# A change to a kernel

A Trainium2 kernel in raw Bass. Each change is traced through the code before it is run; then its result is given, and at the end why.

## The inputs

From the reference program:

~~~python
D_MODEL = 1024
BATCH = 1
SEQ = 256
DEPTH = 2
EPS = 1e-6
RET_HEADS = 4
RET_DK = 128
RET_DV = 128
RET_CHUNK = 128
ROPE_BASE = 10000.0
DA_PATTERNS = ((128, 1), (512, 4), (2048, 16))
DA_HEADS_PER_GROUP = 4
DA_HEADS = DA_HEADS_PER_GROUP * len(DA_PATTERNS)
DA_DH = 64
ML_HEADS = 4
ML_DK = 64
ML_DV = 128
ML_CHUNK = 128
ML_CONV = 4
D_FF = 2816
N_EXPERTS = 8
TOP_K = 2
D_FF_EXPERT = 3584
SPLIT_SIZES = (RET_HEADS * RET_DK, RET_HEADS * RET_DK, RET_HEADS * RET_DV, RET_HEADS * RET_DV,
               DA_HEADS * DA_DH, DA_HEADS * DA_DH, DA_HEADS * DA_DH,
               ML_HEADS * ML_DK, ML_HEADS * ML_DK, ML_HEADS * ML_DV, ML_HEADS * ML_DV, ML_HEADS, ML_HEADS,
               D_MODEL, D_MODEL, D_MODEL)
P_IN = sum(SPLIT_SIZES)
kernel_name = 'hybrid_gated_retention_dilattn_mlstm_moe'
_drawn_inputs = setup_inputs
def setup_inputs(seed: int = 0) -> dict:
    key = jax.random.key(seed)
    ks = jax.random.split(key, 24)
    f32 = jnp.float32
    def nrm(k, shape, scale):
        return jax.random.normal(k, shape, f32) * scale
    n_dense = (DEPTH + 1) // 2
    n_moe = DEPTH // 2
    ret_w = RET_HEADS * RET_DV
    da_out = DA_HEADS_PER_GROUP * DA_DH
    ml_w = ML_HEADS * ML_DV
    return {
        'x': nrm(ks[0], (BATCH, SEQ, D_MODEL), 1.0),
        'norm1_w': 1.0 + nrm(ks[1], (DEPTH, D_MODEL), 0.05),
        'w_in': nrm(ks[2], (DEPTH, D_MODEL, P_IN), D_MODEL ** -0.5),
        'ret_norm_w': 1.0 + nrm(ks[3], (DEPTH, ret_w), 0.05),
        'da_q_norm_w': 1.0 + nrm(ks[4], (DEPTH, DA_DH), 0.05),
        'da_k_norm_w': 1.0 + nrm(ks[5], (DEPTH, DA_DH), 0.05),
        'ml_conv_w': nrm(ks[6], (DEPTH, ML_CONV, 2 * ML_HEADS * ML_DK), ML_CONV ** -0.5),
        'ml_i_bias': nrm(ks[7], (DEPTH, ML_HEADS), 0.1),
        'ml_f_bias': jnp.linspace(3.0, 6.0, ML_HEADS, dtype=f32)[None, :] + nrm(ks[8], (DEPTH, ML_HEADS), 0.1),
        'ml_norm_w': 1.0 + nrm(ks[9], (DEPTH, ml_w), 0.05),
        'w_br_ret': nrm(ks[10], (DEPTH, ret_w, D_MODEL), ret_w ** -0.5),
        'w_br_da': nrm(ks[11], (DEPTH, da_out, D_MODEL), da_out ** -0.5),
        'w_br_ml': nrm(ks[12], (DEPTH, ml_w, D_MODEL), ml_w ** -0.5),
        'w_out': nrm(ks[13], (DEPTH, D_MODEL, D_MODEL), D_MODEL ** -0.5),
        'norm2_w': 1.0 + nrm(ks[14], (DEPTH, D_MODEL), 0.05),
        'ffn_w_gate': nrm(ks[15], (n_dense, D_MODEL, D_FF), D_MODEL ** -0.5),
        'ffn_w_up': nrm(ks[16], (n_dense, D_MODEL, D_FF), D_MODEL ** -0.5),
        'ffn_w_down': nrm(ks[17], (n_dense, D_FF, D_MODEL), D_FF ** -0.5),
        'moe_w_router': nrm(ks[18], (n_moe, D_MODEL, N_EXPERTS), D_MODEL ** -0.5),
        'moe_b_router': nrm(ks[19], (n_moe, N_EXPERTS), 0.01),
        'moe_w_gate': nrm(ks[20], (n_moe, N_EXPERTS, D_MODEL, D_FF_EXPERT), D_MODEL ** -0.5),
        'moe_w_up': nrm(ks[21], (n_moe, N_EXPERTS, D_MODEL, D_FF_EXPERT), D_MODEL ** -0.5),
        'moe_w_down': nrm(ks[22], (n_moe, N_EXPERTS, D_FF_EXPERT, D_MODEL), D_FF_EXPERT ** -0.5),
    }
def setup_inputs(seed=0):
    import zlib
    import numpy as np
    out = dict(_drawn_inputs(seed))
    spreads = {}
    factors = {'da_q_norm_w': 7.983, 'da_k_norm_w': 4.295, 'ml_i_bias': 64.0, 'moe_b_router': 3.716}
    for name, (base, spread) in spreads.items():
        noise = np.random.default_rng([zlib.crc32(name.encode()), seed]).standard_normal(out[name].shape)
        drawn = base * np.exp(spread * noise) if base else spread * noise
        out[name] = __import__('jax').numpy.asarray(drawn.astype(out[name].dtype))
    for name, factor in factors.items():
        out[name] = (out[name] * factor).astype(out[name].dtype)
    return out
~~~

## The kernel

This version passes the check below. Parts that the changes do not touch are left out, as marked.

~~~python
from contextlib import ExitStack
import math
import numpy as np
import concourse.bass as bass
from concourse import mybir
F32 = mybir.dt.float32
F32R = mybir.dt.float32r
I32 = mybir.dt.int32
ALU = mybir.AluOpType
ACT = mybir.ActivationFunctionType
AX = mybir.AxisListType.X
P = 128
D = 1024
KD = D // P
S = 256
TT = S // P
DEPTH = 2
# ... lines 18 to 23 left out
MH, MDK, MDV = 4, 64, 128
TAPS = 4
FF = 2816
NE, FE = 8, 3584
C = 512
SLOT = 4 * C
KH = KD // 2
# ... lines 31 to 62 left out
ITEMS = NE + EXTRA
E_LANES = tuple(s % 4 for s in range(4)) + tuple(s % 3 for s in range(6)) + tuple(s % 4 for s in range(E_SLOTS - 10))
E_HEAD, E_PAIR = 10, 2 * ROUND
CAP = P
def _raw_places():
    table, seen, held = {}, [0] * 6, [None] * 6
    for layer in range(DEPTH):
# ... lines 70 to 89 left out
def build(nc, a):
    with ExitStack() as ctx:
# ... lines 92 to 97 left out
        def sem(name):
            return ctx.enter_context(nc.semaphore(name))
# ... lines 100 to 106 left out
        hhi = sb("hhi", [P, KD, S], F32R)
        hlo = sb("hlo", [P, KD, S], F32R)
        ahi = sb("ahi", [P, 4, S], F32R)
        alo = sb("alo", [P, 4, S], F32R)
        w1 = sb("w1", [P, TT * D])
        w2 = sb("w2", [P, GH * BLK])
        w4a = sb("w4a", [P, 4, S + TAPS - 1])
# ... lines 114 to 118 left out
        idx = sb("idx", [P, 12 + ITEMS], I32)
        ps = ctx.enter_context(nc.psum_tensor("ps", [P, 8, 512], F32))
# ... lines 121 to 132 left out
        def par(name, at, n=1):
            return small[:, SMALL[name][0] + at:SMALL[name][0] + at + n]
        zf = z[:, :, :].rearrange("p t n -> p (t n)")
        ident, tri, ones, iota = con("ident"), con("tri"), con("ones"), con("iota")
# ... lines 137 to 140 left out
        def stat(at, n):
            return st[:, at:at + n]
        ss2, rstd2 = stat(0, 2), stat(2, 2)
# ... lines 144 to 153 left out
        lg = stat(252, 16).rearrange("p (t n) -> p t n", t=TT)
        m1 = stat(268, 16).rearrange("p (t n) -> p t n", t=TT)
        m2 = stat(284, 16).rearrange("p (t n) -> p t n", t=TT)
        rt = stat(300, 16).rearrange("p (t n) -> p t n", t=TT)
        v12 = stat(316, 8).rearrange("p (t n) -> p t n", t=TT)
        posx = stat(324, 16).rearrange("p (t n) -> p t n", t=TT)
        slotx, slotg, slott = (stat(c, 2 * TT).rearrange("p (c t) -> p c t", c=2) for c in (356, 360, 366))
        tokf, rest = stat(364, TT), stat(370, TT)
        cnt, big, rank = stat(372, 8), stat(380, 8), stat(388, 8)
        eidf = stat(396, 16)
# ... lines 164 to 171 left out
        w1t = w1[:, :].rearrange("p (t n) -> p t n", t=TT)
# ... lines 173 to 181 left out
        pick = spare[:, at:at + TT * CAP].rearrange("p (t n) -> p t n", t=TT)
        at_decay = CONST["decay"][0]
        rows_of = (w1t, const[:, at_decay:at_decay + TT * D].rearrange("p (t d) -> p t d", t=TT))
        slot_row = [[idx[:, c * TT + t:c * TT + t + 1] for t in range(TT)] for c in range(2)]
        tok_id = [idx[:, 2 * TT + t:2 * TT + t + 1] for t in range(TT)]
        table_row = [[idx[:, 6 + c * TT + t:7 + c * TT + t] for t in range(TT)] for c in range(2)]
        idx_now, idx_all = idx[:, 10:11], idx[:, 12:12 + ITEMS]
# ... lines 189 to 195 stand in the diff
        raw_b = [sem(f"raw_b{i}") for i in range(RING_B)]
        hi_done = sem("hi_done")
        split = sem("split")
        narrow_hi, narrow_lo = sem("narrow_hi"), sem("narrow_lo")
        total_in, mean_ok, root_ok, half_ok = sem("total_in"), sem("mean_ok"), sem("root_ok"), sem("half_ok")
        used = sem("used")
        ident_in, consts_in, x_in, out_done = sem("ident_in"), sem("consts_in"), sem("x_in"), sem("out_done")
        x_more, raw_second = sem("x_more"), sem("raw_second")
        small_in, raw_first, hi_first, lo_first = sem("small_in"), sem("raw_first"), sem("hi_first"), sem("lo_first")
        dve_chain = sem("dve_chain")
        x_rest = sem("x_rest")
        x_half, y_half, tok_ok, table_in = sem("x_half"), sem("y_half"), sem("tok_ok"), sem("table_in")
        rstd_ok, diag_ok, rrow_mm = sem("rstd_ok"), sem("diag_ok"), sem("rrow_mm")
        ht_turned, ht_hi, ht_lo = sem("ht_turned"), sem("ht_hi"), sem("ht_lo")
        yt_turned = sem("yt_turned")
        conv_pad, conv_y, conv_act = (sem(n) for n in ("conv_pad", "conv_y", "conv_act"))
        z8_mm, row_abs, row_exp, row_ln, rows_ok = (
            sem(n) for n in ("z8_mm", "row_abs", "row_exp", "row_ln", "rows_ok"))
        col_t, col_sb, col_exp = sem("col_t"), sem("col_sb"), sem("col_exp")
        z_out, g_out = sem("z_out"), sem("g_out")
        rg_act, mo_act = sem("rg_act"), sem("mo_act")
        rot_step = sem("rot_step")
        rqk_t, rqk_sb, rsc_mm, rsc_sb, rpv_mm, rpv_sq, ro_out = (
            sem(n) for n in ("rqk_t", "rqk_sb", "rsc_mm", "rsc_sb", "rpv_mm", "rpv_sq", "ro_out"))
        dsq, dsum, dn_ok = sem("dsq"), sem("dsum"), sem("dn_ok")
        dqk_t, dqk_sb, dsc_mm, dsc_sb, dexp, dp_t, dp_sb, dpv_mm, dpv_sb = (
            sem(n) for n in ("dqk_t", "dqk_sb", "dsc_mm", "dsc_sb", "dexp", "dp_t", "dp_sb", "dpv_mm", "dpv_sb"))
        dln, dlse, dwt, do_out = sem("dln"), sem("dlse"), sem("dwt"), sem("do_out")
        ml_stored, spread_in, mdw_in, mdw, msc_mm, msc_sb, mpv_mm, mh_sb, msq, mo_out = (
            sem(n) for n in ("ml_stored", "spread_in", "mdw_in", "mdw", "msc_mm", "msc_sb", "mpv_mm", "mh_sb", "msq", "mo_out"))
# ... lines 226 to 231 stand in the diff
            sem(n) for n in ("pick_ok", "gather_mm", "gt_hi", "gt_lo", "y_ok"))
        table_clear, table_zero, table_out, table_rows, slots_ok, tok_stored = (
            sem(n) for n in ("table_clear", "table_zero", "table_out", "table_rows", "slots_ok", "tok_stored"))
        idx_ok, tok_in, rows_filled, rows_out, passed, spread_t, spread_sb, y_part = (
            sem(n) for n in ("idx_ok", "tok_in", "rows_filled", "rows_out", "passed", "spread_t", "spread_sb", "y_part"))
        y_hi, y_lo, scat_mm, slot_in, row_sum = sem("y_hi"), sem("y_lo"), sem("scat_mm"), sem("slot_in"), sem("row_sum")
        pool_chain, late_pick, rest_ok = sem("pool_chain"), sem("late_pick"), sem("rest_ok")
        def number(layer, phase, s, r=0):
            at = layer * (A_SLOTS + F_SLOTS) + (A_SLOTS if phase == "B" else 0) + s
            return r * ROUND + at
        def ordinal(layer, s):
            return layer * F_SLOTS + s
        def lane(layer, phase, s):
# ... lines 245 to 254 left out
        def wait_lo(eng, layer, phase, s, r=0):
            eng.wait_ge(split, number(layer, phase, s, r) + 1)
        def wait_split(eng, layer, phase, s, r=0):
# ... lines 258 to 265 left out
        def hi_of(act, layer, phase, s, r=0):
            act.wait_ge(raw_signal(layer, phase, s), raw_count(layer, phase, s, r))
            if number(layer, phase, s) >= RING_L:
                act.wait_ge(used, number(layer, phase, s, r) + 1 - RING_L)
            n = width(layer, phase, s)
            nc.scalar.activation(whi[:, lane(layer, phase, s), 0:n], raw_slot(layer, phase, s)[:, 0:n],
                                 ACT.Copy).then_inc(hi_done, 1)
        def lo_of(dve, layer, phase, s, r=0):
# ... lines 274 to 284 left out
        def e_hi_of(act, s, r):
# ... lines 286 to 292 left out
            nc.scalar.activation(e_lane(s)[0], ringb[:, s % RING_B, :], ACT.Copy).then_inc(hi_done, 1)
# ... lines 294 to 297 left out
        def wait_used(eng, layer, phase, s, r=0):
# ... lines 299 to 319 left out
        def _(sp):
            def load(layer, phase, s, src, r=0, k=KH):
                wait_split(sp, layer, phase, s, r)
                dst = raw_slot(layer, phase, s)[:, 0:width(layer, phase, s)].rearrange("p (k n) -> p k n", k=k)
                sp.dma_start(dst, src).then_inc(raw_signal(layer, phase, s), 16)
            def part(w, k0, kn, c0, n):
# ... lines 326 to 336 left out
            for layer in range(DEPTH):
                w_in = a["w_in"][layer]
                for h in range(2):
                    if layer == 0 and h == 0:
                        sp.dma_start(raw_slot(0, "A", 0)[:, SLOT // 2:].rearrange("p (k n) -> p k n", n=C),
                                     part(w_in, KH // 2, KH // 2, IN_QK, C)).then_inc(raw_a[0], 16)
# ... lines 343 to 353 left out
                for q in range(2, N_Q):
                    c0, _, n = chunk(q)
# ... lines 356 to 388 left out
                else:
# ... lines 390 to 412 left out
                    with sp.Fori(1, items) as j:
                        load_round(sp.value_load(eid[0:1, bass.ds(j, 1)], min_val=0, max_val=NE - 1), j)
            dst = a["out"].rearrange("b (t p) d -> p (b t) d", p=P)
            for h in range(2):
                for t in range(TT):
                    sp.wait_ge(x_end, 2 * h + t + 1)
                    sp.dma_start(dst[:, t, h * C:(h + 1) * C], x[:, t, h * C:(h + 1) * C]).then_inc(out_done, 16)
# ... lines 420 to 426 stand in the diff
            def split_gates(layer):
                src = par("gates", layer * KD * 8, KD * 8).rearrange("p (k g) -> p k g", g=8)
                if layer == 0:
                    for v in (ghi, glo):
                        pool.tensor_scalar(v[:, :, MH:32], ident[:, 0:32 - MH].unsqueeze(1).to_broadcast(
                            [P, KD, 32 - MH]), 0.0, None, ALU.mult)
# ... lines 433 to 466 left out
            for layer in range(DEPTH):
# ... lines 468 to 475 left out
                if layer == 0:
                    for k in range((ITEMS - NE + 1) // TT):
                        pool.dma_start(out_rows[(NE - 1) * P + k * S:(NE - 1) * P + (k + 1) * S, :],
                                       a["x"].rearrange("b s d -> (b s) d")).then_inc(rows_filled, 16)
                inverse_root(rrs, rss, RDV, root_ok)
                spread_rows(layer)
# ... lines 482 to 488 stand in the diff
            pool.wait_ge(tok_ok, TT)
            pool.dma_start(tok_rows.rearrange("(t p) d -> p t d", p=P), w1t).then_inc(tok_stored, 16)
            links = [0]
            def link(ins):
                links[0] += 1
                ins.then_inc(pool_chain, 1)
                pool.wait_ge(pool_chain, links[0])
# ... lines 496 to 498 left out
            part = root[:, 16:48].rearrange("p (c t n) -> p c t n", c=2, t=TT)
# ... lines 500 to 534 left out
            pool.tensor_copy(idx[:, 6:6 + 2 * TT], slott.rearrange("p c t -> p (c t)")).then_inc(slots_ok, 1)
            link(pool.tensor_scalar(rest[:, 0:1], eidf[:, 14:15], float(CAP), None, ALU.mult))
            link(pool.tensor_tensor(tokf, slotx[:, 1, :], rest[:, 0:1].to_broadcast([P, TT]), ALU.subtract))
            pool.wait_ge(gather_mm, 2)
# ... lines 539 to 553 left out
            pool.wait_ge(rows_filled, (ITEMS - NE + 1) // TT * 16)
# ... lines 555 to 558 left out
            with pool.Fori(0, last) as j:
                wait_then(gather_mm, j * 2 + 2)
                pool.tensor_copy(idx_now, idx[:, bass.ds(j + 13, 1)]).then_inc(idx_ok, 1)
                wait_then(idx_ok, j + 1)
                pool.indirect_dma_start(tok, None, tok_rows, at_rows(idx_now)).then_inc(tok_in, 16)
# ... lines 564 to 566 left out
            wait_then(gather_mm, last * 2 + 2)
# ... lines 568 to 575 left out
        def row(n, k):
            return k if n % 3 == 0 else (k + KH) % KD
        @block.tensor
        def _(pe):
            def mm3(out, lh, ll, rh, rl, start, stop):
                nc.tensor.matmul(out, lh, rh, start=start, stop=False)
                nc.tensor.matmul(out, ll, rh, start=False, stop=False)
                return nc.tensor.matmul(out, lh, rl, start=False, stop=stop)
            def mm(out, l, r, start=True, stop=True):
                return nc.tensor.matmul(out, l, r, start=start, stop=stop)
            def turn(out, src):
                n = src.shape[0]
                return nc.tensor.transpose(out, src, ident[0:n, 0:n])
# ... lines 589 to 610 left out
            def warm(n):
                for _ in range(n):
                    mm(ps[:, 0, 0:P], ident, ident)
            def turn_tokens(src, n, done, banks):
                for b in banks:
                    for kk in range(2):
                        for t in range(TT):
                            m = turn(ps[:, turn_bank(n, b), kk * S + t * P:kk * S + (t + 1) * P],
                                     src[:, t, (2 * b + kk) * P:(2 * b + kk + 1) * P])
                    m.then_inc(done, 1)
# ... lines 621 to 624 left out
            for layer in range(DEPTH):
# ... lines 626 to 834 left out
                for half in range(2):
                    for kh in range(2):
                        if kh == 0:
                            pe.wait_ge(br_out, layer * 6 + 5 + half)
                        product(layer, "A", S_BR + 5 + 2 * half + kh, 0, (2 * (1 - half), 2 * (1 - half) + 1),
                                (hhi, hlo), row(1, KH * kh), kh == 0, kh == 1,
                                mid=(lambda: turn_y(1)) if half == 0 and kh == 0 else None,
                                ready=4 * (3 * layer + 1) + 2 * kh if half == 0 else None)
                        if half == 1 and kh == 0:
# ... lines 844 to 851 stand in the diff
                        for h in range(2):
                            product(0, "B", s + h, r, (0, 1), (hhi, hlo), row(2, KH * h), h == 0, h == 1, n)
                    def f_up(s, i, r=0, n=C):
                        pe.wait_ge(a_ok, i * 2)
                        for h in range(2):
                            product(0, "B", s + h, r, (2, 3), (hhi, hlo), row(2, KH * h), h == 0, h == 1, n)
# ... lines 858 to 904 left out
                    f_last(s + 4, 1, 0, (ahi, alo), 0, 4, True).then_inc(used, 1)
# ... lines 906 to 914 left out
                    for t in range(TT):
                        m = f_last(s + 7, t, 1, (hhi, hlo), KD - kl, kl, False)
                    m.then_inc(used, 1)
                    continue
                pe.wait_ge(narrow_lo, DEPTH + 1)
                for h in range(2):
                    if h == 0:
# ... lines 922 to 953 stand in the diff
                def e_gate(s, n, r, item=None):
                    pe.wait_ge(silu, n + F_TILES)
                    e_product(s, r, 0, item)
# ... lines 957 to 965 left out
                def e_down(s, n, r, h, at=0, first=False, last=False):
# ... lines 967 to 969 left out
                    for half in range(2):
                        for kk in range(2):
                            k = 2 * h + kk
                            m = mm3(ps[:, 3 + half, :], ahi[:, k, at:at + CAP], alo[:, k, at:at + CAP],
                                    hi[:, kk, half * C:(half + 1) * C], lo[:, kk, half * C:(half + 1) * C],
                                    first and k == 0, last and k == 3)
                    m.then_inc(used, 1)
                def gather():
                    pe.wait_ge(pick_ok, 1)
                    for k in range(KD):
                        for t in range(TT):
                            m = mm(ps[:, 5 + k // 4, k % 4 * P:(k % 4 + 1) * P], w1t[:, t, k * P:(k + 1) * P],
                                   pick[:, t, :], start=t == 0, stop=t == 1)
                        if k % KH == KH - 1:
                            m.then_inc(gather_mm, 1)
                def turn_gathered(n):
                    pe.wait_ge(tok_in, n * 16)
                    for k in range(KD):
                        m = turn(ps[:, 5 + k // 4, k % 4 * P:(k % 4 + 1) * P], tok[:, k * P:(k + 1) * P])
                        if k % KH == KH - 1:
                            m.then_inc(gather_mm, 1)
                def turn_picks():
                    pe.wait_ge(late_pick, 1)
                    for t in range(TT):
                        m = turn(ps[:, 7, t * P:(t + 1) * P], pick[:, t, :])
# ... lines 995 to 1008 left out
                def scatter():
                    pe.wait_ge(spread_sb, 1)
                    for k, bank in enumerate((5, 6, 7, 2)):
# ... lines 1012 to 1015 left out
                        mm(ps[:, bank, :], to, ylo[:, half], start=False).then_inc(scat_mm, 1)
                def item(j, more=True):
# ... lines 1018 to 1058 left out
        def _(act):
            def turned_hi(n, done, dcount, scale, banks):
                for b in banks:
                    act.wait_ge(done, dcount + b + 1)
                    for kk in range(2):
                        k = 2 * b + kk
                        src = ps[:, turn_bank(n, b), kk * S:(kk + 1) * S]
# ... lines 1066 to 1069 left out
            nc.scalar.activation(root[:, 0:1], root[:, 64:65], ACT.Copy).then_inc(table_in, 1)
            act.wait_ge(small_in, 16)
            for layer in range(DEPTH):
# ... lines 1073 to 1075 left out
                if layer == 0:
                    first, raw = whi[:, 0, :], raw_slot(0, "A", 0)
                    turned_hi(0, ht_turned, 0, norm1, (0,))
                    for k, landed in enumerate((raw_first, raw_second)):
                        act.wait_ge(landed, 16)
                        nc.scalar.activation(first[:, k * C:(k + 1) * C], raw[:, k * C:(k + 1) * C],
                                             ACT.Copy).then_inc(hi_first, 1)
                    turned_hi(0, ht_turned, 0, norm1, (1,))
                    act.wait_ge(raw_a[0], 16)
                    nc.scalar.activation(first[:, SLOT // 2:], raw[:, SLOT // 2:], ACT.Copy).then_inc(hi_done, 1)
                    act.wait_ge(raw_signal(0, "A", 1), raw_count(0, "A", 1, 0))
                    for k, done in enumerate((hi_first, hi_done)):
                        cols = slice(k * (SLOT // 2), (k + 1) * (SLOT // 2))
                        nc.scalar.activation(whi[:, 1, cols], raw_slot(0, "A", 1)[:, cols], ACT.Copy).then_inc(done, 1)
# ... lines 1090 to 1096 left out
                nc.scalar.activation(rowt[:, 2, :], rowt[:, 3, :], ACT.Exp, scale=-1.0).then_inc(row_exp, 1)
                act.wait_ge(row_exp, L)
                nc.scalar.activation(rowt[:, 3, :], rowt[:, 2, :], ACT.Ln, bias=ones[0:MH, 0:1]).then_inc(row_ln, 1)
# ... lines 1100 to 1126 left out
                def da_turned(g):
                    act.wait_ge(dqk_t, layer * NG + g + 1)
                    for b, w in enumerate(("qn", "kn")):
                        m = nc.scalar.activation(qk[:, 2 * b:2 * b + 2, :],
                                                 ps[:, 4 + b, :].rearrange("p (c s) -> p c s", c=2), ACT.Copy,
                                                 scale=par(w, layer))
                    m.then_inc(dqk_sb, 1)
                def da_exp(g):
                    for h in range(GH):
                        if h % 2 == 0:
                            act.wait_ge(dsc_sb, 2 * (layer * NG + g) + h // 2 + 1)
                        for t, o in enumerate((slice(0, P), slice(P, BLK))):
                            m = nc.scalar.activation(blk2[:, h, o], blk2[:, h, o], ACT.Exp, bias=dneg[:, g, t, h:h + 1],
                                                     accum_out=dl[:, g, t, h:h + 1])
# ... lines 1141 to 1154 left out
                def gate_out(q, func=ACT.Copy):
                    wait_used(act, layer, "A", 3 + 2 * q)
                    _, c, n = chunk(q)
                    for t in range(TT):
                        m = nc.scalar.activation(z[:, t, c:c + n], ps[:, pair(q) + t, 0:n], func,
                                                 scale=rstd2[:, t:t + 1])
# ... lines 1161 to 1178 left out
                def out_hi(n, bank, dst, k0, scale):
                    act.wait_ge(ot_t, layer * 5 + n + 1)
                    for kk in range(2):
                        src = ps[:, bank, kk * S:(kk + 1) * S]
# ... lines 1183 to 1215 left out
                out_hi(4, 5, hhi, 2, lambda k: par("mln", layer * 4 + 2 + k))
                for s in range(S_BR + 4, S_BR + 7):
                    hi_of(act, layer, "A", s)
                def norm2(k):
                    return par("norm2", layer * KD + k)
                for half in range(2):
                    turned_hi(3 * layer + 1, yt_turned, 4 * layer, None, (2 * half, 2 * half + 1))
# ... lines 1223 to 1231 stand in the diff
                        if s > 2:
                            act.wait_ge(a_ok, i * 2)
                        for t in range(TT):
                            nc.scalar.activation(sil_sb[:, t, 0:n], ps[:, t, 0:n], ACT.Silu,
                                                 scale=rstd2[:, t:t + 1]).then_inc(silu, 1)
                    def f_hi(i, dst, n=4):
                        for t in range(TT):
                            act.wait_ge(a_t, i * 2 + t + 1)
                            nc.scalar.activation(dst[:, :, t * P:(t + 1) * P],
                                                 ps[:, 4 + t, 0:n * P].rearrange("p (k c) -> p k c", k=n),
                                                 ACT.Copy).then_inc(a_hi, 1)
# ... lines 1243 to 1260 left out
                    hi_of(act, 0, "B", F_SLOTS - 1)
                    hi_of(act, 1, "A", 0)
                    turned_hi(3, ht_turned, 8, lambda k: par("norm1", KD + k), (0, 1))
                    hi_of(act, 1, "A", 1)
                    continue
                act.wait_ge(rstd_ok, 2 * DEPTH)
                nc.scalar.activation(w1t[:, 1, :], x[:, 1, :], ACT.Copy, scale=rstd2[:, 1:2]).then_inc(tok_ok, 1)
                act.wait_ge(lg_d, 1)
                nc.scalar.activation(v12[:, :, 2:3], v12[:, :, 2:3], ACT.Exp).then_inc(lg_e, 1)
                def gathered_hi(n):
                    for k in range(KD):
                        if k % KH == 0:
# ... lines 1273 to 1279 stand in the diff
                    act.wait_ge(a_ok, n + F_TILES)
                    nc.scalar.activation(sil_sb[:, 0, :], ps[:, 0, :], ACT.Silu).then_inc(silu, 1)
                def e_hi(n, at=0):
                    act.wait_ge(a_t, n + (F_TILES + 1))
                    nc.scalar.activation(ahi[:, :, at:at + CAP], ps[:, 2, :].rearrange("p (k c) -> p k c", k=4),
                                         ACT.Copy).then_inc(a_hi, 1)
                def y_out(s, r, n):
                    wait_used(act, 1, "B", s, r)
                    act.wait_ge(rows_out, n * 16)
                    nc.scalar.activation(ysb[:, :], ps[:, 3:5, :].rearrange("p h n -> p (h n)"),
                                         ACT.Copy).then_inc(y_ok, 1)
# ... lines 1291 to 1295 left out
                def item(j):
# ... lines 1297 to 1305 left out
                    if isinstance(j, int):
# ... lines 1307 to 1312 left out
                        nc.scalar.activation(spread[:, :], ps[:, 7, 0:S], ACT.Copy).then_inc(spread_sb, 1)
# ... lines 1314 to 1344 left out
                for half in range(2):
                    act.wait_ge(y_part, half + 1)
                    nc.scalar.activation(yhi[:, half * C:(half + 1) * C], ps[:, 3 + half, :], ACT.Copy).then_inc(y_hi, 1)
        @block.vector
        def _(dve):
            V = nc.vector
            chained = [0]
            def link(ins):
                chained[0] += 1
                ins.then_inc(dve_chain, 1)
                dve.wait_ge(dve_chain, chained[0])
            def wait_root(n):
                dve.wait_ge(root_ok, layer * 3 + n + 1)
            def squares(half):
                for t in range(TT):
                    v = x[:, t, half * C:(half + 1) * C]
                    m = V.tensor_tensor_reduce(out=w1t[:, t, half * C:(half + 1) * C], in0=v, in1=v, scale=1.0,
                                               scalar=0.0, op0=ALU.mult, op1=ALU.add,
                                               accum_out=ssh[:, half, t:t + 1])
# ... lines 1364 to 1367 left out
            def minus_hi(out, src, scale, hi):
                if scale is None:
                    return V.tensor_tensor(out, src, hi.bitcast(F32), ALU.subtract)
                return V.scalar_tensor_tensor(out=out, in0=src, scalar=scale, in1=hi.bitcast(F32),
                                              op0=ALU.mult, op1=ALU.subtract)
# ... lines 1373 to 1383 left out
            for layer in range(DEPTH):
# ... lines 1385 to 1389 left out
                if layer == 0:
# ... lines 1391 to 1402 left out
                    for k, (made, done) in enumerate(((hi_first, lo_first), (hi_done, split))):
                        dve.wait_ge(made, (KH // 2 + 1, 2)[k])
# ... lines 1405 to 1450 left out
                def z_copy(q, r=0):
                    wait_used(dve, layer, "A", 3 + 2 * q, r)
                    _, c, n = chunk(q)
                    for t in range(TT):
                        dst, src = z[:, t, c:c + n], ps[:, pair(q) + t, 0:n]
                        if q == Q_MV:
                            dst, src = ml_value[:, t, :, 0:MDV], src.rearrange("p (h d) -> p h d", d=MDV)
# ... lines 1458 to 1662 left out
                turned_lo(3 * layer + 1, None, (2, 3))
                lo_a(S_BR + 7)
                lo_a(S_BR + 8)
                def norm2(k):
# ... lines 1667 to 1678 stand in the diff
                total()
                if layer == 0:
                    lo_of(dve, layer, "B", 2)
                turned_lo(3 * layer + 2, norm2, (2, 3))
                if layer == 0:
# ... lines 1684 to 1734 left out
                    turned_lo(3, lambda k: par("norm1", KD + k), (0, 1))
                    lo_of(dve, 1, "A", 1)
                    f_sum(s0 + 7, 1)
                    dve.wait_ge(d_out, F_SUMS)
# ... lines 1739 to 1756 stand in the diff
                    link(V.tensor_reduce(v, src, AX, ALU.max))
                    link(V.tensor_tensor(m, src, v.to_broadcast([P, TT, NE]), ALU.is_equal))
                    for t in range(TT):
                        c = V.tensor_tensor_scan(cum[:, t, :], ones[:, 0:NE], m[:, t, :], 0.0, ALU.mult, ALU.add)
                    link(c)
                    link(V.scalar_tensor_tensor(out=m, in0=cum, scalar=1.0, in1=m, op0=ALU.is_equal, op1=ALU.mult))
                first_max(lg, v12[:, :, 0:1], m1, rt)
# ... lines 1764 to 1766 left out
                V.tensor_tensor(rt, m1, m2, ALU.add).then_inc(sel_ok, 1)
# ... lines 1768 to 1771 left out
                dve.wait_ge(cnt_mm, 1)
                dve.wait_ge(sel_ok, 1)
                link(V.scalar_tensor_tensor(out=posx[:, :, 0:NE], in0=ps[:, 1, 0:16].rearrange("p (t n) -> p t n", t=TT),
                                            scalar=1000.0, in1=rt, op0=ALU.add, op1=ALU.mult))
                link(V.tensor_scalar(posx[:, :, 0:NE], posx[:, :, 0:NE], 1000.0, None, ALU.subtract))
# ... lines 1777 to 1783 stand in the diff
                def second(n):
                    link(V.scalar_tensor_tensor(out=selx, in0=rank, scalar=float(n + 1), in1=big,
                                                op0=ALU.is_equal, op1=ALU.mult))
                def pick_sum(src, dst):
                    link(V.tensor_tensor_reduce(out=cnt, in0=selx, in1=src, scale=1.0, scalar=0.0, op0=ALU.mult,
                                                op1=ALU.add, accum_out=dst))
# ... lines 1790 to 1792 left out
                V.tensor_copy(eid[:, :], eidf[0:1, :]).then_inc(route_ok, 1)
# ... lines 1794 to 1797 left out
                    V.tensor_tensor(act_sb[:, 0, :], sil_sb[:, 0, :], ps[:, 1, :], ALU.mult).then_inc(a_ok, 1)
                def e_lo(n, at=0):
                    dve.wait_ge(a_hi, n + (F_TILES + 1))
                    minus_hi(alo[:, :, at:at + CAP], ps[:, 2, :].rearrange("p (k c) -> p k c", k=4), None,
# ... lines 1802 to 1812 stand in the diff
                    dve.wait_ge(slot_in, 2 * TT * 16)
                    for t in range(TT):
                        V.scalar_tensor_tensor(out=x[:, t, :], in0=rows_of[c][:, t, :],
# ... lines 1816 to 1823 left out
                def item(j, more=True):
# ... lines 1825 to 1867 left out
                for half in range(2):
                    dve.wait_ge(y_hi, half + 1)
                    cols = slice(half * C, (half + 1) * C)
                    minus_hi(ylo[:, cols], ps[:, 3 + half, :], None, yhi[:, cols]).then_inc(y_lo, 1)
# ... lines 1872 to 1884 left out
    half = RDV // 2
# ... lines 1886 to 1936 left out
~~~

## The check

Each version is built for the chip and then run in the instruction-level simulator with its race detector on. The run must end, and the outputs must be finite and agree with the reference within bounds. A version can fail by a data race, a semaphore race, a deadlock, NaN or inf, wrong values, a read of memory that it has not written, or a refusal by the build. The simulator fills memory that was never written with NaN and refuses most reads of bytes that still belong to an earlier tile. The race detector takes semaphore waits and drains, with what follows from them, as order. Queue order serves between TensorE's matmuls and transposes, except in the row-tile case below; on another engine it does not order a compute instruction's write after an earlier compute instruction's read, whatever the distance. It also counts as data races, when nothing orders them, two engines on one PSUM bank and 32-partition quadrant, reads included; two matmuls from different row tiles of one tiling mode into one bank and quadrant; and two Pool instructions in which different Q7 cores both read or both write the same 16 partitions, the cores being counted from each operand's start partition. A wait on an engine's compute instruction covers its earlier compute instructions. Most reads of SBUF or PSUM bytes last written under another tensor's name are refused, padding included.

## Change 1, to the kernel above

~~~diff
--- before.py
+++ after.py
@@ -189,7 +189,8 @@
         tok = w1t[:, 0, :]
         ml_value = z[:, :, Z_MV:Z_MO].rearrange("p t (h n) -> p t h n", n=MDV + 1)
         ml_sum = ps[:, 4:8, 0:2 * (MDV + 1)].rearrange("p b (c n) -> p b c n", n=MDV + 1)
-        nhi, nlo = (v[:, 0, 0:KD * NE] for v in (ahi, alo))
+        router = ahi[:, 0, 0:KD * 2 * NE].rearrange("p (k c e) -> p k c e", c=2, e=NE)
+        logit_rows, fold = w4a[0:2 * NE, 0, 0:S], stat(340, NE)[0:2 * NE]
         ghi, glo = (v[:, 0:2, :].rearrange("p a n -> p (a n)")[:, 0:KD * GW].rearrange("p (k g) -> p k g", g=GW)
                     for v in (ahi, alo))
         raw_a = [sem(f"raw_a{i}") for i in range(6)]
@@ -226,6 +227,7 @@
         ot_t, ot_hi, ot_lo, br_half, br_out = (sem(n) for n in ("ot_t", "ot_hi", "ot_lo", "br_half", "br_out"))
         sig_ok, x_end = sem("sig_ok"), sem("x_end")
         silu, a_ok, a_t, a_hi, a_lo, d_out = (sem(n) for n in ("silu", "a_ok", "a_t", "a_hi", "a_lo", "d_out"))
+        router_mm, logit_sb, x_quarter = sem("router_mm"), sem("logit_sb"), sem("x_quarter")
         lg_mm, lg_e, lg_d, sel_ok, cnt_mm, route_ok = (
             sem(n) for n in ("lg_mm", "lg_e", "lg_d", "sel_ok", "cnt_mm", "route_ok"))
         pick_ok, gather_mm, gt_hi, gt_lo, y_ok = (
@@ -420,7 +422,10 @@
             sp.wait_ge(out_done, 2 * TT * 16)
         @block.gpsimd
         def _(pool):
-            def split_narrow(src):
+            def split_router():
+                src = par("router", 0, KD * NE).rearrange("p (k e) -> p k e", e=NE)
+                nhi, nlo = router[:, :, 0, :], router[:, :, 1, :]
+                pool.tensor_tensor(fold, ident[0:2 * NE, 0:NE], ident[0:2 * NE, NE:2 * NE], ALU.add)
                 pool.tensor_copy(nhi, src).then_inc(narrow_hi, 1)
                 pool.wait_ge(narrow_hi, DEPTH + 1)
                 pool.tensor_tensor(nlo, src, nhi.bitcast(F32), ALU.subtract).then_inc(narrow_lo, 1)
@@ -482,7 +487,7 @@
                 inverse_root(mrs, mss, MDV, root_ok)
                 if layer == DEPTH - 1:
                     wait_used(pool, layer, "A", S_BR + 1)
-                    split_narrow(par("router", 0, KD * NE))
+                    split_router()
                 inverse_root(rstd2, ss2, D, rstd_ok)
             def at_rows(ap):
                 return bass.IndirectOffsetOnAxis(ap=ap, axis=0)
@@ -844,8 +849,11 @@
                             pe.wait_ge(x_half, 2 * layer + 1)
                             turn_tokens(x, 3 * layer + 2, ht_turned, (0, 1))
                 def turn_rest():
+                    if layer == DEPTH - 1:
+                        pe.wait_ge(x_quarter, 1)
+                        turn_tokens(x, 3 * layer + 2, ht_turned, (2,))
                     pe.wait_ge(x_half, 2 * layer + 2)
-                    turn_tokens(x, 3 * layer + 2, ht_turned, (2, 3))
+                    turn_tokens(x, 3 * layer + 2, ht_turned, (3,) if layer == DEPTH - 1 else (2, 3))
                 if layer == 0:
                     def f_gate(s, i, r=0, n=C):
                         pe.wait_ge(silu, i * 2)
@@ -922,32 +930,33 @@
                         pe.wait_ge(ht_lo, 4 * (3 * layer + 2) + 2)
                     else:
                         turn_rest()
-                        warm(6)
+                        warm(4)
                     for k in range(KH * h, KH * h + KH):
                         if h == 1 and k % 2 == 0:
                             pe.wait_ge(ht_lo, 4 * (3 * layer + 2) + k // 2 + 1)
-                        for t in range(TT):
-                            kr = row(2, k)
-                            m = mm3(ps[:, 2 + t, 0:NE], hhi[:, kr, t * P:(t + 1) * P],
-                                    hlo[:, kr, t * P:(t + 1) * P], nhi[:, k * NE:(k + 1) * NE],
-                                    nlo[:, k * NE:(k + 1) * NE], k == 0, k == KD - 1)
+                        for v in (hhi, hlo):
+                            m = mm(ps[0:2 * NE, 2, 0:S], router[:, k].rearrange("p c e -> p (c e)"), v[:, row(2, k), :],
+                                   start=k == 0 and v is hhi, stop=k == KD - 1 and v is hlo)
+                m.then_inc(router_mm, 1)
+                pe.wait_ge(logit_sb, 1)
+                for t in range(TT):
+                    m = mm(ps[:, 3, t * NE:(t + 1) * NE], logit_rows[:, t * P:(t + 1) * P], fold)
                 m.then_inc(lg_mm, 1)
-                warm(11)
+                warm(6)
                 pe.wait_ge(sel_ok, 1)
-                mm(ps[:, 1, 0:NE], tri, rt[:, 0, :])
-                mm(ps[:, 1, NE:2 * NE], tri, rt[:, 1, :], stop=False)
-                mm(ps[:, 1, NE:2 * NE], ones, rt[:, 0, :], start=False)
-                mm(ps[:, 1, 2 * NE:3 * NE], ones, rt[:, 0, :], stop=False)
-                mm(ps[:, 1, 2 * NE:3 * NE], ones, rt[:, 1, :], start=False).then_inc(cnt_mm, 1)
-                warm(5)
+                mm(ps[:, 1, 0:2 * NE], tri, rt.rearrange("p t n -> p (t n)"), stop=False)
+                mm(ps[:, 1, NE:2 * NE], ones, rt[:, 0, :], start=False).then_inc(cnt_mm, 1)
+                mm(ps[:, 4, 0:NE], ones, rt[:, 0, :], stop=False)
+                mm(ps[:, 4, 0:NE], ones, rt[:, 1, :], start=False).then_inc(cnt_mm, 1)
+                warm(2)
                 def e_product(s, r, bank, item=None):
                     for h in range(2):
-                        if item is not None:
-                            pe.wait_ge(gt_lo, item * 2 + h + 1)
                         wait_lo(pe, 1, "B", s + h, r)
                         hi, lo = (w.rearrange("p (k n) -> p k n", k=KH) for w in e_lane(s + h))
                         for kk in range(KH):
                             k = KH * h + kk
+                            if item is not None and kk % 2 == 0:
+                                pe.wait_ge(gt_lo, item * (KD // 2) + k // 2 + 1)
                             m = mm3(ps[:, bank, :], hhi[:, k, 0:CAP], hlo[:, k, 0:CAP], hi[:, kk, :], lo[:, kk, :],
                                     k == 0, k == KD - 1)
                         m.then_inc(used, 1)
@@ -1223,9 +1232,12 @@
                     hi_of(act, layer, "A", S_BR + 7 + half)
                 hi_of(act, layer, "B", 0)
                 turned_hi(3 * layer + 2, ht_turned, 8 * layer + 4, norm2, (0, 1))
-                for s in range(1, 3):
-                    hi_of(act, layer, "B", s)
+                hi_of(act, layer, "B", 1)
+                if layer == 0:
+                    hi_of(act, layer, "B", 2)
                 turned_hi(3 * layer + 2, ht_turned, 8 * layer + 4, norm2, (2, 3))
+                if layer > 0:
+                    hi_of(act, layer, "B", 2)
                 if layer == 0:
                     def f_silu(s, i, r=0, n=C):
                         wait_used(act, 0, "B", s, r)
@@ -1273,7 +1285,7 @@
                             act.wait_ge(gather_mm, n * 2 + k // KH + 1)
                         m = nc.scalar.activation(hhi[:, k, 0:CAP], ps[:, 5 + k // 4, k % 4 * P:(k % 4 + 1) * P], ACT.Copy,
                                                  scale=par("norm2", KD + k))
-                        if k % 4 == 3:
+                        if k % 2 == 1:
                             m.then_inc(gt_hi, 1)
                 def e_silu(s, n, r):
                     wait_used(act, 1, "B", s, r)
@@ -1667,12 +1679,29 @@
                     return par("norm2", layer * KD + k)
                 def x_add(half):
                     wait_used(dve, layer, "A", S_BR + 6 + 2 * half)
-                    v = x[:, :, half * C:(half + 1) * C]
-                    V.tensor_tensor(v, v, ps[:, 2 * (1 - half):2 * (1 - half) + 2, :], ALU.add).then_inc(x_half, 1)
+                    b, c0, n = 2 * (1 - half), 0, C
+                    if layer == DEPTH - 1 and half == 1:
+                        c0, n = C // 2, C // 2
+                        v = x[:, :, C:C + c0]
+                        V.tensor_tensor(v, v, ps[:, b:b + 2, 0:c0], ALU.add).then_inc(x_quarter, 1)
+                    v = x[:, :, half * C + c0:half * C + c0 + n]
+                    V.tensor_tensor(v, v, ps[:, b:b + 2, c0:c0 + n], ALU.add).then_inc(x_half, 1)
+                    if c0:
+                        dve.wait_ge(x_quarter, 1)
                     dve.wait_ge(x_half, 2 * layer + half + 1)
                     squares(half)
+                def route_constants():
+                    V.memset(posx[:, :, :], -1000.0)
+                    link(V.memset(eidf, 0.0))
+                    link(V.tensor_copy(eidf[:, 0:NE], iota[:, 0:NE]))
+                    link(V.tensor_tensor_reduce(out=w1t[:, 0, 0:P], in0=ident, in1=iota, scale=1.0, scalar=0.0,
+                                                op0=ALU.mult, op1=ALU.add, accum_out=tokf[:, 0:1]))
+                    link(V.tensor_scalar(tokf[:, 1:2], tokf[:, 0:1], float(P), None, ALU.add))
+                    V.tensor_copy(idx[:, 2 * TT:3 * TT], tokf)
                 x_add(0)
                 lo_of(dve, layer, "B", 0)
+                if layer == DEPTH - 1:
+                    route_constants()
                 turned_lo(3 * layer + 2, norm2, (0, 1))
                 lo_of(dve, layer, "B", 1)
                 x_add(1)
@@ -1739,18 +1768,13 @@
                     squares(1)
                     total()
                     continue
-                V.memset(posx[:, :, :], -1000.0)
-                link(V.memset(eidf, 0.0))
-                link(V.tensor_copy(eidf[:, 0:NE], iota[:, 0:NE]))
-                link(V.tensor_tensor_reduce(out=w1t[:, 0, 0:P], in0=ident, in1=iota, scale=1.0, scalar=0.0,
-                                            op0=ALU.mult, op1=ALU.add, accum_out=tokf[:, 0:1]))
-                link(V.tensor_scalar(tokf[:, 1:2], tokf[:, 0:1], float(P), None, ALU.add))
-                V.tensor_copy(idx[:, 2 * TT:3 * TT], tokf)
                 dve.wait_ge(rstd_ok, 2 * DEPTH)
                 V.tensor_scalar(w1t[:, 0, :], x[:, 0, :], rstd2[:, 0:1], None, ALU.mult).then_inc(tok_ok, 1)
+                dve.wait_ge(router_mm, 1)
+                V.tensor_copy(logit_rows, ps[0:2 * NE, 2, 0:S]).then_inc(logit_sb, 1)
                 dve.wait_ge(lg_mm, 1)
                 for t in range(TT):
-                    m = V.scalar_tensor_tensor(out=lg[:, t, :], in0=ps[:, 2 + t, 0:NE], scalar=rstd2[:, t:t + 1],
+                    m = V.scalar_tensor_tensor(out=lg[:, t, :], in0=ps[:, 3, t * NE:(t + 1) * NE], scalar=rstd2[:, t:t + 1],
                                                in1=par("rb", 0, NE), op0=ALU.mult, op1=ALU.add)
                 link(m)
                 def first_max(src, v, m, cum):
@@ -1777,7 +1801,8 @@
                 for t in range(TT):
                     m = V.tensor_scalar(pick[:, t, :], iota, posx[:, t, 0:1], None, ALU.is_equal)
                 m.then_inc(pick_ok, 1)
-                link(V.tensor_scalar(big, ps[:, 1, 16:24], float(CAP), None, ALU.is_gt))
+                dve.wait_ge(cnt_mm, 2)
+                link(V.tensor_scalar(big, ps[:, 4, 0:NE], float(CAP), None, ALU.is_gt))
                 link(V.tensor_tensor_scan(rank, ones[:, 0:NE], big, 0.0, ALU.mult, ALU.add))
                 V.tensor_scalar(eidf[:, 14:15], rank[:, NE - 1:NE], float(NE - 1), None, ALU.add)
                 link(V.tensor_scalar(eidf[:, 15:16], rank[:, NE - 1:NE], float(NE), None, ALU.add))
@@ -1802,11 +1827,11 @@
                              ahi[:, :, at:at + CAP]).then_inc(a_lo, 1)
                 def e_lo_tokens(j):
                     for k in range(KD):
-                        if k % 4 == 0:
-                            dve.wait_ge(gt_hi, j * 2 + k // 4 + 1)
+                        if k % 2 == 0:
+                            dve.wait_ge(gt_hi, j * (KD // 2) + k // 2 + 1)
                         m = minus_hi(hlo[:, k, 0:CAP], ps[:, 5 + k // 4, k % 4 * P:(k % 4 + 1) * P],
                                      par("norm2", KD + k), hhi[:, k, 0:CAP])
-                        if k % 4 == 3:
+                        if k % 2 == 1:
                             m.then_inc(gt_lo, 1)
                 def add_rows(c):
                     dve.wait_ge(rest_ok, 1)
~~~

### Trace

1. The hunks, in order.
- `router` is `ahi[:, 0, 0:128]` as k, c, e. `logit_rows` is `w4a[0:16, 0, 0:256]` and `fold` is `stat(340, 8)[0:16]`.
- New semaphores are `router_mm`, `logit_sb` and `x_quarter`.
- Pool `split_router` writes `fold` and both halves of `router`.
- `turn_rest` splits block 2 from block 3 in layer 1.
- PE router logits become [16, 256] in bank 2, then two fold matmuls in bank 3. Counts go to banks 1 and 4. `gt_lo` waits become finer.
- ACT moves `hi_of` of B 2, and `gt_hi` is raised per pair of k.
- DVE splits `x_add(1)`, moves the routing constants earlier, copies the logits, waits `cnt_mm` 2, and raises `gt_lo` per pair.

2. Views. KD·2·NE = 128, inside the 256 columns of an `ahi` row. `router[:, k]` is 2×8 contiguous, so `p c e -> p (c e)` merges to [128, 16]. The right side `v[:, row(2, k), :]` is [128, 256]. Both are F32R and the output is `ps[0:16, 2, 0:256]`, 1 KiB of one bank. These operands are legal.

3. Arithmetic. Row c·8+e of bank 2 sums `(hhi + hlo)` against high (c=0) or low (c=1) weights. `fold` is `ident[0:16, 0:8] + ident[0:16, 8:16]`, so row r has a one at column r mod 8. `logit_rows[:, t*P:(t+1)*P]` transposed times `fold` gives [128, 8], high plus low, for each token. All four partial products are present, where the old form dropped low·low. The weight index k and the row `row(2, k)` pair as they did.

4. Accumulation flags. Start is set only at k=0 with `hhi`, stop only at k=7 with `hlo`; k runs 0..3 then 4..7. In bank 3 the t=1 start clears bits that t=0 set, but data remains and neither group adds again. In bank 1 the first matmul covers columns 0:16, then `ones` adds onto 8:16, whose bits are set. Columns 0:8 get no stop of their own; the Trainium skill says that flag has no observable effect on hardware. The sums equal the old ones.

5. Is `fold` ordered before PE reads it? It carries no increment, but Pool issues it before the copies that raise `narrow_hi` and `narrow_lo`. PE's `pe.wait_ge(narrow_lo, DEPTH + 1)` covers earlier Pool work. Columns 340..347 lie after `posx` (324..339) and before `slotx` (356). Statistics defined in left-out lines are not visible. No printed name overlaps.

6. `ahi` row 0, columns 64..127, are newly written by Pool's `split_router`. The guard `wait_used(pool, layer, "A", S_BR + 1)` remains, and the old `nhi` used the same row. The next printed writer is `e_hi`, after `a_t`, which PE raises after the router matmuls.

7. `x_add(1)` in layer 1: b = 0, c0 = 256. The first part writes x 512..767 from `ps[:, 0:2, 0:256]` and raises `x_quarter` to 1; the second writes 768..1023 and raises `x_half` to 4. Block 2 in `turn_tokens` reads columns (4+kk)·128, 512..767 exactly; block 3 reads 768..1023. DVE waits for both signals before `squares(1)`. `ht_turned` still rises once per block in order 2, 3, so ACT's counts hold.

8. PE may now transpose block 2 while DVE still reads banks 0 and 1. Does `turn_bank(5, 2)` avoid them? Its body is left out. Gather transposes use 5 and 6, and the bank cannot be 2 or 3, since old router sums lay open there across `turn_rest`. Bank 1 is not excluded by a printed line, so this remains unproven. `warm(4)` writes bank 0 only after `x_half` 4, which covers both DVE reads.

9. Logit handshake. PE raises `router_mm`, then waits `logit_sb`. DVE gets there after `turned_lo(2, 3)` and `rstd_ok`, neither of which needs the fold. DVE copies bank 2, raises `logit_sb`, and waits `lg_mm`. There is no cycle. PE reaches bank 2 only after `ht_lo` 22, which DVE raises after `x_add(0)` read banks 2 and 3.

10. `w4a` has no writer or reader printed near this point. The DVE copy writes all 16×256 values before PE reads them. `rstd_ok` and `router_mm` order it behind earlier Pool and PE work. Left-out uses cannot be judged.

11. Routing constants now follow `x_add(0)`. Their reduce writes `w1t[:, 0, 0:128]`, which `squares(0)` wrote shortly before. The intervening `link(V.memset(eidf, 0.0))` waits on `dve_chain`, covering those earlier DVE writes. `squares(1)` writes columns 512..1023, disjoint. `w1t[:, 0, :]` is rewritten only after `rstd_ok`, by which time later links and waits have passed. `tokf` is linked before `idx` columns 4:6 are copied. Pool's overwrite of `tokf` comes after the routing results it consumes.

12. Counts. DVE waits `cnt_mm` 1 before bank 1 and `cnt_mm` 2 before bank 4. Bank 4 is free at the write: PE has waited `ht_lo` 20+3+1 = 24, so any turned block there has been read. Can `e_down` overwrite bank 4 during the `big` read? The products wait for `gt_lo`, which DVE raises after routing in program order, so the read is done. Writes to bank 1 for the up product follow `gather`, which waits `pick_ok`, raised after the `posx` read.

13. Token splits. Each item adds 4 to `gt_hi` and `gt_lo`. Item 0: DVE waits 1, 2, 3, 4 at k = 0, 2, 4, 6, and PE likewise. Item 1: 5..8. Last item L: 4L+1..4L+4. Within `e_product`, kk = 0 and 2 give k = 0, 2, 4, 6, so each pair is covered and the last wait shows the whole item's reads are finished. No printed wait still uses the old factor of 2.

14. ACT's move: `hi_of` keeps order 0, 1, 2, so `hi_done` counts do not shift. Could DVE need B 2 before `x_add(1)`? The printed early `lo_of` of B 2 is under `layer == 0`; `turned_hi(2, 3)` needs only PE and `x_add(1)`. No cycle appears.

15. No printed line yields a failure. The riskiest new access is the bank of the block 2 transpose beside the banks 0 and 1 read, which rests on an unseen `turn_bank`. Second are the bytes of `w4a` and `stat(340)`. Among new printed accesses, the fold matmuls are the most exposed, and `pe.wait_ge(logit_sb, 1)` closes them. The forecast is a pass, with a race as the likeliest miss.

Verdict before the run: it passes the check (chance of passing: 80 in 100).

### Result

The version failed with a data race.

~~~text
PsumBankConflict: PSUM bank conflict (core 0): DVE READ(ps) and the earlier Activation READ(ps) both use PSUM bank 5, partitions 0-31, and nothing orders them: the earlier instruction is Activation instruction #392 and engine DVE is only synchronized with Activation instructions through #390.
Prior Instruction I-7130 : ACT Activation out=[dt.float32r@sb_hhi_set+768:[[2048, 128], [1, 128]]] in=[dt.float32@ps_set+2944:[[4096, 128], [1, 128]], 0, dt.float32@sb_small_set+27:[[288, 128], [1, 1]], 0] func=ActivationFunctionType.Copy  update:S[gt_hi]++1
Current Instruction I-8674 : DVE TensorScalarPtr wait:S[gt_hi]>=1 out=[dt.float32r@sb_hlo_set:[[2048, 128], [1, 128]]] in=[dt.float32@ps_set+2560:[[4096, 128], [1, 128]], dt.float32@sb_small_set+24:[[288, 128], [1, 1]], dt.float32@sb_hhi_set:[[2048, 128], [1, 128]]] op0=AluOpType.mult reverse0=False op1=AluOpType.subtract reverse1=False apply_transpose=False is_tensor_scalar_addr=False is_scalar_tensor_tensor=True is_tensor_tensor_scan=False negate_second_output=False 
~~~

## Trying a fix

The DVE read starts at `ps` element 2560, column 0 of bank 5: k=0 in `e_lo_tokens`, behind `gt_hi` 1. The Activation read starts at 2944 = 2560 + 384, the same bank's k=3 in `gathered_hi`. Raised at every odd k, `gt_hi` reaches 1 after k=1 (#390), so k=2 and k=3 (#391, #392) are still free to read bank 5 beside DVE. The old signal came after k=3. The new `k % 2 == 1` on ACT, matched by DVE's pairwise wait, set it off. Step 13 counted pairs, not banks. Bank 6 has the same slip: k=4 waits for 3, while k=6 and k=7 still read. DVE must wait for a bank's second raise. Changing its wait alone keeps PE's pairwise `gt_lo` starts.

~~~diff
--- before.py
+++ after.py
@@ -1828,6 +1828,6 @@
                 def e_lo_tokens(j):
                     for k in range(KD):
-                        if k % 2 == 0:
-                            dve.wait_ge(gt_hi, j * (KD // 2) + k // 2 + 1)
+                        if k % 4 == 0:
+                            dve.wait_ge(gt_hi, j * (KD // 2) + k // 2 + 2)
                         m = minus_hi(hlo[:, k, 0:CAP], ps[:, 5 + k // 4, k % 4 * P:(k % 4 + 1) * P],
                                      par("norm2", KD + k), hhi[:, k, 0:CAP])
~~~

For item j the waits become 4j+2 at k=0 and 4j+4 at k=4, so all four ACT reads of bank 5, then of bank 6, precede DVE's. Each item still raises `gt_hi` four times, and ACT's raises need nothing from DVE's same-item low parts, so no cycle appears. `gt_lo` stays pairwise, and its PE products touch neither bank. The remaining risk is a later fault at left-out lines, such as a wait with the old counts. Chance of passing: 85 in 100.

The patched version passed the check.

The run confirms that the patched version passes the check; it was not run on a chip. The patch cures the fault. DVE's reads of k=0 and 1, and of 4 and 5, no longer run beside ACT's later reads of the same bank, so ACT's raises after k=1 and k=5 release no DVE read. PE's pairwise `gt_lo` waits stay. ACT could instead raise `gt_hi` once per bank, with DVE's waits counted to match.

## Why change 1 failed

The rule in the check and in the Trainium skill's PSUM page goes by bank and 32-partition quadrant, reads against reads included, so disjoint columns do not help. Before the change, the increment at `k % 4 == 3` released DVE only when ACT had left the bank.

A chip could return wrong data too: the page reports a collision error and wrong data for ScalarE and VectorE reads of one bank and quadrant at once, when the accesses overlap.

The trace in hindsight. Step 13 fell short. Its counts, "4L+1..4L+4", hold, and "each pair is covered" is true of the operands that PE reads. But it assumed that a finer signal is safe once producer and consumer values match, and never asked which bank each pair lies in or what ACT does next after the increment. The unchanged index `5 + k // 4` beside the new `if k % 2 == 1:` was the line to set against those counts.

Step 15 is false where it says "No printed line yields a failure" and names the fold matmuls as the most exposed access.

The open question in step 8, over the block 2 transpose, concerns lines that the patch does not touch. The patched version keeps them, and its run reported no conflict there.

To carry over. When a change signals more often between two engines that access PSUM, work out the bank and 32-partition quadrant of each part. Two accesses by different engines to one bank and quadrant need an order between them, even for disjoint columns and read against read. Where an increment is to give that order, it must come after the first engine's last access there before the second engine's turn.
